# A change to a kernel

A Trainium2 kernel in Tile. Each change is traced through the code before it is run; then its result is given, and at the end why.

## The inputs

From the reference program:

~~~python
D_MODEL = 1024
BATCH = 1
SEQ = 1024
DEPTH = 1
CTX_LEN = 256
GRID_W = 64
HEAD_DIM = 128
N_HEADS_GDN = 4
N_HEADS_RET = 4
W_GDN = N_HEADS_GDN * HEAD_DIM
W_RET = N_HEADS_RET * HEAD_DIM
MIX_WIDTH = W_GDN + W_RET
IN_COLS = 4 * W_GDN + 4 * N_HEADS_GDN + 4 * W_RET
CONV_K = 5
CHUNK = 64
D_FF = ((8 * D_MODEL + 3 * 256 - 1) // (3 * 256)) * 256
ROPE_THETA = 10000.0
ROPE_SEQ_PAIRS = 16
ROPE_ROW_PAIRS = 24
ROPE_COL_PAIRS = 24
HALF = HEAD_DIM // 2
NORM_EPS = 1e-6
HEAD_DIM_2 = 64
ROPE_BASE = 10000.0
EPS = 1e-6
BLK = 128
A_HEADS = 8
A_KV_HEADS = 2
WINDOW = 128
SSM_HEADS = 16
SSM_HEADDIM = 64
SSM_INNER = SSM_HEADS * SSM_HEADDIM
SSM_GROUPS = 2
SSM_STATE = 128
SSM_CONV = 3
SSM_CHUNK = 128
SSM_BC = SSM_GROUPS * SSM_STATE
SSM_XBC = SSM_INNER + 2 * SSM_BC
C_HEADS = 8
C_KV_HEADS = 2
D_FF_2 = 2816
FFN_CONV = 3
A_Q_W = A_HEADS * HEAD_DIM_2
A_KV_W = A_KV_HEADS * HEAD_DIM_2
C_Q_W = C_HEADS * HEAD_DIM_2
C_KV_W = C_KV_HEADS * HEAD_DIM_2
def setup_inputs(seed=0):
    out = dict(first_inputs(seed))
    for name, value in second_inputs(seed + 1).items():
        if name != "x":
            out[name + "_2"] = value
    return out
def setup_inputs(seed=0):
    import zlib
    import numpy as np
    out = dict(_drawn_inputs(seed))
    spreads = {}
    factors = {'gdn_norm_g': 3.543,
     'ret_norm_g': 3.171,
     'ctx_2': 5.016,
     'norm1_2': 4.718,
     'norm2_2': 3.719,
     'a_sink_2': 8.0,
     'ssm_conv_b_2': 8.0,
     'ssm_D_2': 8.0,
     'ssm_norm_2': 7.468,
     'c_q_norm_2': 8.0,
     'c_k_norm_2': 8.0,
     'ffn_conv_b_2': 8.0}
    for name, (base, spread) in spreads.items():
        noise = np.random.default_rng([zlib.crc32(name.encode()), seed]).standard_normal(out[name].shape)
        drawn = base * np.exp(spread * noise) if base else spread * noise
        out[name] = jnp.asarray(drawn.astype(out[name].dtype))
    for name, factor in factors.items():
        out[name] = (out[name] * factor).astype(out[name].dtype)
    return out
~~~

## The kernel

This version passes the check below. Parts that the changes do not touch are left out, as marked.

~~~python
import itertools
from contextlib import ExitStack
import numpy as np
import concourse.bass as bass
import concourse.bacc as bacc
import concourse.tile as tile
from concourse import mybir
from concourse.bass_utils import run_bass_kernel_spmd
F32 = mybir.dt.float32
F32R = mybir.dt.float32r
BF16 = mybir.dt.bfloat16
I32 = mybir.dt.int32
# ... lines 13 to 15 left out
PSUM = bass.MemoryType.PSUM
DRAM = bass.MemoryType.DRAM
P = 128
DM = 1024
KT = DM // P
L = 1024
LC = 256
T = L + LC
NCH = T // P
# ... lines 25 to 35 left out
        self.parts, self.at, self.n = [], {}, 0
    def add(self, name, a):
        a = np.ascontiguousarray(a, dtype=np.float32).reshape(P, -1)
        self.at[name] = (self.n, self.n + a.shape[1])
# ... lines 40 to 112 left out
    return np.ascontiguousarray(t.reshape(2, 8, P, 2, 32).transpose(2, 0, 1, 3, 4), dtype=np.float32)
# ... lines 114 to 155 left out
class Kern:
    def __init__(self, nc, tc, ctx, ins, out, pat, cat, tap=None):
        self.nc, self.tc, self.ctx, self.d, self.out = nc, tc, ctx, ins, out
        self.pat, self.cat, self.taps = pat, cat, tap or {}
        self.pools = {}
        self.bufs = {}
        self.uid = 0
    def pool(self, name, bufs=1, ctx=None, **kw):
        p = (ctx or self.ctx).enter_context(self.tc.tile_pool(name=name, bufs=bufs, reuse_waits="tile", **kw))
        self.pools[name] = p
        return p
    def t(self, pool, shape, tag, dt=F32, bufs=None):
        self.uid += 1
        bufs = self.bufs.get((pool, tag), bufs)
        kw = {} if bufs is None else {"bufs": bufs}
        return self.pools[pool].tile(list(shape), dt, name=f"{tag}_{self.uid}", tag=tag, **kw)
    def tap(self, name, ap):
        if name in self.taps:
            self.nc.sync.dma_start(self.taps[name], ap)
    def pc(self, name):
        a, b = self.pat[name]
        return self.par[:, a:b]
# ... lines 178 to 187 left out
        for _ in range(3):
# ... lines 189 to 213 left out
        nc.scalar.activation(t, x, AF.Tanh, scale=0.5)
        nc.vector.scalar_tensor_tensor(out=out, in0=t, scalar=1.0, in1=x, op0=ALU.add, op1=ALU.mult)
        nc.vector.tensor_scalar(out=out, in0=out, scalar1=0.5, scalar2=None, op0=ALU.mult)
    def weight(self, dram, pool="w", tag="", split=0, into=None):
        nc = self.nc
        r = self.t("w", (P, KT, P), "wr")
        hi, lo = into or (self.t(pool, (P, KT, P), n + tag, F32R) for n in ("wh", "wl"))
        nc.sync.dma_start(r.rearrange("p (m k) c -> p m k c", m=split) if split else r, dram)
        nc.scalar.copy(hi, r)
        nc.vector.tensor_sub(lo, r, hi)
        return hi, lo
    def gemm(self, w, act, n, nk=KT, tag="g"):
        hi, lo = w
        ps = self.t("psum", (P, 512), tag)
        i, last = 0, 3 * nk - 1
        for a, b in ((hi, act[0]), (hi, act[1]), (lo, act[0])):
            for k in range(nk):
                self.nc.tensor.matmul(ps[:, :n], a[:, k], b[:, k], start=i == 0, stop=i == last)
                i += 1
        return ps[:, :n]
    def adaln_head(self, dram, sc, bias, out):
        nc = self.nc
        ps = self.t("psum", (P, 512), "md")
        for m0 in (0, 4, 8, 12):
# ... lines 238 to 247 left out
            for j in range(2):
# ... lines 249 to 253 left out
                for i, m in enumerate(mv):
                    at = 2 * (m0 + m) + j
# ... lines 256 to 265 left out
        ps = self.t("psum", (P, 512), tag)
# ... lines 267 to 275 left out
        ps = self.t("psum", (P, 512), tag)
# ... lines 277 to 280 left out
    def normalise(self, x, n):
        r = self.norm_rows(x, n)
        R = self.rows_bcast(r, n // P)
# ... lines 284 to 292 left out
    def split(self, hi, lo, src):
        self.nc.scalar.copy(hi, src)
        self.nc.vector.tensor_sub(lo, src, hi)
# ... lines 296 to 305 left out
    def H(self):
        return self.t("H", (P, KT, 512), "H", F32R)
    def block1_mixer(self):
# ... lines 309 to 318 left out
        self.mod2 = self.t("const", (P, 32), "mod2")
        self.mod2h = self.t("const", (P, 16, 2), "mod2h")
        ada = self.t("const", (P, 16, 2), "ada1")
        gs = self.t("const", (P, KT, 2), "gs1")
# ... lines 323 to 346 left out
        with ExitStack() as s1:
# ... lines 348 to 353 left out
            A, K, B = self.gdn_gemm, self.gdn_keys, self.gdn_blocks
# ... lines 355 to 401 left out
    def dram(self, name, shape):
        return self.t("dram", shape, name)
    def ab_part(self, act, n, out):
        ps = self.t("psum", (P, 512), "g")
# ... lines 406 to 418 left out
    def rope(self, out, ps, tab, n, scale=1.0):
# ... lines 420 to 445 left out
    def gates(self):
# ... lines 447 to 450 left out
        ps = self.t("psum", (P, 512), "mb")
# ... lines 452 to 454 left out
        pv = ps[:, :160].rearrange("p (c x d h) -> p x d h c", c=NCH, x=2, d=2)
# ... lines 456 to 466 left out
        A = self.t("small", (P, 8), "g_A")
# ... lines 468 to 470 left out
        ps = self.t("psum", (P, 512), "mb")
# ... lines 472 to 489 left out
        ps = self.t("psum", (P, 512), "mb")
# ... lines 491 to 499 left out
        for j, dst in ((1, self.k_d[h]), (2, self.v_d[h]), (0, self.q_d[h]), (3, self.z_d[h])):
# ... lines 501 to 521 left out
        acc = self.t("mix", (P, T + 2), "acc")[:, 0:L]
# ... lines 523 to 527 left out
    def slot(self, n=T, tag="s"):
# ... lines 529 to 543 left out
    def decay(self, h, d, c0, m, rows_first, tag="s"):
# ... lines 545 to 549 left out
        for c in range(n):
            nc.scalar.activation(ch(s, c), ch(s, c), AF.Exp, bias=self.gcol(self.g_nG if rows_first else self.g_G, h, d, c0 + c),
                                 scale=1.0 if rows_first else -1.0)
# ... lines 553 to 592 left out
        ps = self.t("psum", (P, 512), "mb")
# ... lines 594 to 622 left out
    def spill(self, dst, h, j, src, c0=0):
        n = src.shape[1] // P
        self.nc.sync.dma_start(dst[c0:c0 + n, :, h, j].rearrange("c p t -> p c t"), c3(src))
    def gdn_blocks(self, h):
# ... lines 627 to 642 left out
        for j in range(31):
            n = 31 - j
            tp = self.t("mix", (P, 256), "subst")
# ... lines 646 to 653 left out
    def gdn_inverse(self, h):
# ... lines 655 to 657 left out
        for b, m in self.banks():
            for d in range(2):
                n = m * P
                D, DT = self.bd
                for q in range(4):
                    r = slice(32 * q, 32 * q + 32)
                    sl = slice(16 * d + b, 16 * d + b + m)
                    nc.scalar.copy(D[r, :m, r], Dc.rearrange("p (m c) -> p m c", c=32)[r, sl])
                    nc.scalar.copy(DT[r, :m, r], DTc.rearrange("p (m c) -> p m c", c=32)[r, sl])
                def mm(lhs, rhs):
# ... lines 668 to 694 left out
    def gdn_step(self, i, cs, S):
# ... lines 696 to 719 left out
        for d, c in dirs:
            pv = bank("mb")
# ... lines 722 to 821 left out
    def ret_states(self, h):
# ... lines 823 to 832 left out
        for j, (src, dst) in enumerate(((kfm, ktm), (vfm, vtm))):
# ... lines 834 to 836 left out
        R = []
        for d in range(2):
# ... lines 839 to 842 left out
            for i in range(NCH - 1):
# ... lines 844 to 848 left out
                dst = ch(sta, nx - 2) if nx >= 2 else self.t("ret", (P, P), "R")
# ... lines 850 to 856 left out
    def ret_out(self, h):
# ... lines 858 to 898 left out
        nc.vector.tensor_tensor(out=c3(o), in0=c3(o), in1=mu.unsqueeze(2).to_broadcast([P, 8, P]), op=ALU.subtract)
        self.head_out(o, 4 + h, self.rng, z, "r")
    def ret_consts(self):
# ... lines 902 to 904 left out
        nc.vector.tensor_scalar(out=t, in0=self.pc("ret_decay_logit"), scalar1=-1.0, scalar2=None, op0=ALU.mult)
# ... lines 906 to 908 left out
        nc.scalar.activation(gc, lg, AF.Exp, scale=float(P))
        ze = self.t("small", (P, 8), "r_ze")
        for e in range(8):
            nc.scalar.activation(ze[:, e:e + 1], self.cc("colf" if e < 4 else "colb"), AF.Exp, scale=lg[:, e:e + 1])
# ... lines 913 to 915 left out
        nc.vector.tensor_scalar(out=self.gng, in0=self.pc("gdn_norm_g"), scalar1=0.5, scalar2=None, op0=ALU.mult)
        nc.vector.tensor_scalar(out=self.rng, in0=self.pc("ret_norm_g"), scalar1=0.5, scalar2=None, op0=ALU.mult)
    def block_diagonals(self):
        self.bd = []
        for j in range(2):
            b = self.t("mix", (P, 4, P), f"bd{j}")
            self.nc.gpsimd.memset(b, 0.0)
            self.bd.append(b)
    def load_half(self, drams):
        hi, lo = (self.t("H", (P, 4, L), "H", F32R) for _ in range(2))
        for t in range(4):
            r = self.t("w", (P, KT, P), "wr").rearrange("p a b -> p (a b)")
            self.nc.sync.dma_start(r, drams[t])
            self.split(hi[:, t], lo[:, t], r)
        return hi, lo
    def add_to_x(self, ps, g, f, m):
        x = self.xt[f][:, m]
        self.nc.vector.scalar_tensor_tensor(out=x, in0=ps, scalar=g[:, m:m + 1], in1=x, op0=ALU.mult, op1=ALU.add)
    def project_halves(self, ys, w, g, after):
        with ExitStack() as s:
            self.pool("wo", ctx=s)
            for h, y in enumerate(ys):
                load = lambda q: self.weight(w[2 * q:2 * q + 2, :, 4 * h:4 * h + 4].rearrange("m p k c -> p m k c"), split=2,
                                             **({} if h == 0 else {"pool": "wo", "tag": str(q)}))
                act = [tuple(a[:, :, f * 512:f * 512 + 512] for a in y) for f in range(2)]
                mm = lambda ws, m, f: self.add_to_x(self.gemm(tuple(a[:, 4 * (m % 2):4 * (m % 2) + 4] for a in ws), act[f], 512, nk=4), g, f, m)
                if h == 0:
                    for m in range(8):
                        if m % 2 == 0:
                            ws = load(m // 2)
                        for f in range(2):
                            mm(ws, m, f)
                else:
                    ws = [load(q) for q in range(4)]
                    for f in range(2):
                        for m in range(8):
                            mm(ws[m // 2], m, f)
                        after(f)
    def block1_rest(self):
        nc = self.nc
        self.nrm = ExitStack()
        self.nrm_pool(self.nrm, side="right")
        gs = self.t("small", (P, KT), "gs_ffn")
        g2 = self.t("small", (P, KT), "g2_ffn")
        nc.vector.scalar_tensor_tensor(out=gs, in0=self.mod1[:, 16:24], scalar=1.0, in1=self.pc("norm_ffn_g"), op0=ALU.add, op1=ALU.mult)
        hs = []
        self.project_halves(self.yh, self.d["w_out"], self.mod1[:, 0:8], lambda f: hs.append(self.norm_mod(self.xt[f], gs, self.mod1[:, 8:16])))
        for f in range(2):
            self.tap(f"xmid{f}", self.xt[f])
        with ExitStack() as s3:
            self.ffn_pool(s3)
            self.boundary_consts()
            self.ffn(hs, g2, lambda m: self.d["w_ffn_in"][m], lambda m: self.d["w_ffn_in"][NF + m], self.d["w_ffn_out"], None,
                     self.boundary, self.ffn1_extra(g2))
            self.ctx2_scan()
    def ffn1_extra(self, g2):
        yield from self.adaln_dve("ada_tail", self.sc1, "ada_b", 16, range(24, 32), self.mod1, "ffn")
        self.nc.vector.tensor_scalar(out=g2, in0=self.mod1[:, 24:32], scalar1=0.5, scalar2=None, op0=ALU.mult)
        yield from self.adaln_dve("mod_head", self.sc2, "b_mod_2", 0, range(16), self.mod2h, "ffn")
        yield from self.ctx2_norm()
        yield from self.adaln_dve("mod_tail", self.sc2[:, :, 0], "b_mod_2", 16, range(32), self.mod2, "ffn")
# ... lines 977 to 990 stand in the diff
        self.mean_eps(ms, ps[:, 0:4])
        self.rsqrt(r, ms, 4)
        return self.apply_norm(x, self.rows_bcast(r, 4), gs, sh)
    def apply_norm(self, x, R, gs, sh):
        nc = self.nc
        hi, lo = self.H(), self.H()
        for k in range(KT):
            t = self.t("nrm", (P, 512), "nt")
            nc.vector.tensor_tensor(out=t, in0=x[:, k], in1=R, op=ALU.mult)
            nc.scalar.activation(t, t, AF.Identity, bias=sh[:, k:k + 1], scale=gs[:, k:k + 1])
            self.split(hi[:, k], lo[:, k], t)
        return hi, lo
    def ffn(self, hs, g2, w_gate, w_up, w_down, conv, after, extra=()):
        nc = self.nc
        extra = iter(extra)
        groups, at = [], 0
        for n in (4, 4, 4, 4, 2, 4):
            groups.append(range(at, at + n))
            at += n
        for g in groups:
            hid = {m: tuple(self.t("ffn", (P, 2, 512), n, F32R) for n in ("hh", "hl")) for m in g}
            def one(m, fs):
                wg = self.weight(w_gate(m))
                ts = self.ffn_gate(m, [self.gemm(wg, hs[f], 512) for f in fs], conv)
                wu = self.weight(w_up(m))
                for f, t in zip(fs, ts):
                    ps = self.gemm(wu, hs[f], 512)
                    nc.vector.tensor_tensor(out=t, in0=t, in1=ps, op=ALU.mult)
                    self.split(hid[m][0][:, f], hid[m][1][:, f], t)
            first = [] if conv or g is not groups[0] else [g[0], g[1]]
            for f in range(2):
                for m in first:
                    one(m, (f,))
            for m in g:
                if m not in first:
                    one(m, (0, 1))
                for _ in range(2):
                    next(extra, None)
# ... lines 1029 to 1031 left out
            ws = {}
            def out(f, m):
                (wh, wl), o = ws[m // per], (m % per) * n
                ps = self.t("psum", (P, 512), "g")
                i = 0
                for wt, j in ((wh, 0), (wh, 1), (wl, 0)):
# ... lines 1038 to 1040 left out
                nc.vector.scalar_tensor_tensor(out=self.xt[f][:, m], in0=ps, scalar=g2[:, m:m + 1], in1=self.xt[f][:, m],
                                               op0=ALU.mult, op1=ALU.add)
            load = lambda q, **kw: self.weight(w_down[q * per:(q + 1) * per, :, g[0]:g[0] + n].rearrange("m p k c -> p m k c"), split=per, **kw)
            if last:
                own = self.t("H", (P, 4, KT, P), "H", F32R)
                for q in range(8 // per):
                    ws[q] = load(q, into=(own[:, 2 * q], own[:, 2 * q + 1]) if q < 2 else None)
                for f in range(2):
                    for m in range(8):
                        out(f, m)
                    after(f)
            else:
                for q in range(8 // per):
                    ws[q] = load(q)
                    next(extra, None)
# ... lines 1056 to 1058 left out
            if g is groups[-2]:
                for _ in extra:
                    pass
    def ffn_gate(self, m, pss, conv):
        nc = self.nc
        if conv:
            raw = self.t("ffn", (P, L + 2), "craw", bufs=1)
            acc = self.t("ffn", (P, L), "cacc", bufs=2)
            for at in (0, L + 1):
# ... lines 1068 to 1077 left out
        ts = []
        for ps in pss:
# ... lines 1080 to 1097 left out
        ps = self.t("psum", (P, 512), "mb")
# ... lines 1099 to 1107 left out
    def ctx2_norm(self):
        nc = self.nc
        self.hc2_d = [self.t("dram", (P, KT, LC), n) for n in ("hc2h", "hc2l")]
        gs = self.t("small", (P, KT), "gs_c2")
        nc.vector.scalar_tensor_tensor(out=gs, in0=self.mod2h[:, 8:16, 1], scalar=1.0, in1=self.pc("norm1_2"), op0=ALU.add, op1=ALU.mult)
        ps = self.t("psum", (P, 512), "md")
# ... lines 1114 to 1127 left out
        R = self.rows_bcast(r, 2)
# ... lines 1129 to 1143 left out
        self.hT, self.br1 = [], []
    def boundary(self, f):
# ... lines 1146 to 1150 left out
        ps = self.sumsq(self.xt[f], self.fg2)
        ms, m2, r1, r2 = (self.t("small", (P, 4), f"b{n}{f}") for n in ("ms", "m2", "r1", "r2"))
# ... lines 1153 to 1161 left out
    def ctx2_scan(self):
# ... lines 1163 to 1165 left out
        for n, d in zip(("hh", "hl"), self.hc2_d):
            hs = [self.t("ffn", (P, 4, LC), n, F32R) for _ in range(2)]
# ... lines 1168 to 1170 left out
        for t in range(10):
            hi, lo = self.weight(self.d["w2_xbc"][t])
# ... lines 1173 to 1181 left out
    def store_x1(self):
        nc = self.nc
        fg = self.pc("final_g")
        for f in range(2):
            R = self.rows_bcast(self.br1[f], 4)
# ... lines 1187 to 1194 left out
    def wide(self, j):
        hi = self.t("pw", (P, KT, 256), "Wh", F32R)
        lo = self.t("pw", (P, KT, 256), "Wl", F32R)
# ... lines 1198 to 1204 left out
        ps = self.t("psum", (P, 512), "g")[:, :256]
# ... lines 1206 to 1251 left out
        for at in range(0, n * 64, 256):
# ... lines 1253 to 1331 left out
    def proj2_ssm(self):
        nc = self.nc
        self.xs_d = self.dram("xs", (NCH, P, DM))
        self.bt_d = self.dram("bt", (NCH, P, 256))
        self.bf_d = self.dram("bf", (8, P, 2, P))
        self.cf_d = self.dram("cf", (8, P, 2, P))
        n = T + 1
        late = []
        for t in range(12):
            w = self.weight(self.d["w2_xbc"][t])
            raw = self.t("xb", (P, T + 3), "xraw", bufs=1)
            acc = self.t("xb", (P, T + 2), "xacc", bufs=2)
            for at in (0, LC + 1, T + 2):
                nc.gpsimd.memset(raw[:, at:at + 1], 0.0)
            if t < 10:
                nc.sync.dma_start(raw[:, 1:1 + LC], self.xc_d[t])
            else:
                nc.gpsimd.memset(raw[:, 1:1 + LC], 0.0)
            for f in range(2):
                nc.scalar.copy(raw[:, LC + 2 + f * 512:LC + 2 + f * 512 + 512], self.gemm(w, self.hT[f], 512))
                yield
                if f == 0 and late:
                    late.pop()()
            cw = self.pc("conv_w_2")[:, 3 * t:3 * t + 3]
            nc.scalar.activation(acc[:, 0:n], raw[:, 0:n], AF.Identity, bias=self.pc("conv_b_2")[:, t:t + 1], scale=cw[:, 0:1])
            for i in (1, 2):
                nc.vector.scalar_tensor_tensor(out=acc[:, 0:n], in0=raw[:, i:i + n], scalar=cw[:, i:i + 1], in1=acc[:, 0:n], op0=ALU.mult, op1=ALU.add)
            nc.scalar.activation(raw[:, 0:n], acc[:, 0:n], AF.Tanh, scale=0.5)
            nc.vector.scalar_tensor_tensor(out=acc[:, 0:n], in0=raw[:, 0:n], scalar=1.0, in1=acc[:, 0:n], op0=ALU.add, op1=ALU.mult)
            def store(t=t, acc=acc):
                lat = acc[:, LC + 1:T + 1]
                if t >= 8:
                    dst = (self.bf_d if t < 10 else self.cf_d)[:, :, t % 2]
                    nc.sync.dma_start(dst.rearrange("c p t -> p c t"), c3(lat))
                if t >= 10:
                    return
                tm = self.t("xb", (P, T), "xtm", bufs=1)
                self.transposes(acc[:, 0:LC], 2, lambda b, m, ps: nc.scalar.mul(tm[:, 0:LC], ps, 0.5), tag="tp")
                self.transposes(lat, 8, lambda b, m, ps: nc.scalar.mul(tm[:, (2 + b) * P:(2 + b + m) * P], ps, 0.5), tag="tp")
                dst = self.xs_d[:, :, t * P:(t + 1) * P] if t < 8 else self.bt_d[:, :, (t - 8) * P:(t - 7) * P]
                nc.sync.dma_start(dst.rearrange("c p t -> p c t"), c3(tm))
            late.append(store)
        late.pop()()
    def proj2_dt(self):
        nc = self.nc
        wd = self.t("pd", (P, KT, 64), "wdt", F32R)
        wr = self.t("pd", (P, KT, 32), "wdtr")
# ... lines 1379 to 1382 left out
        for at, n, act in ((0, LC, self.hc2), (LC, 512, self.hT[0]), (LC + 512, 512, self.hT[1])):
# ... lines 1384 to 1388 left out
        ps = self.t("psum", (P, 512), "md")
# ... lines 1390 to 1398 left out
        A = self.t("small", (P, 32), "s_A")
# ... lines 1400 to 1417 left out
        self.ar_d = self.dram("ar", (8, 32, P))
# ... lines 1419 to 1426 left out
    def by_head(self, out, x, a, n=16):
        v = lambda y: y.rearrange("p (h d) -> p h d", d=64)
        self.nc.vector.tensor_tensor(out=v(out), in0=v(x), in1=a.unsqueeze(2).to_broadcast([P, n, 64]), op=ALU.mult)
    def attention(self, x, sink):
        nc = self.nc
        win = x == "A"
        self.y_d2[x] = self.dram("yt" + x, (2, 64, 8, L))
        rden_d = self.rd_d[x] = self.dram("rd" + x, (8, L))
        nm = self.t("at", (P, 64), "nm" + x, bufs=1)
        d1 = self.t("at", (P, 64), "d1" + x, bufs=1)
        d2 = self.t("at", (P, 64), "d2" + x, bufs=1)
        for kv in range(2):
            K = self.t("at", (P, 2, T), "K", F32R)
            V = self.t("at", (P, NCH, P), "V", F32R)
            nc.sync.dma_start(K.bitcast(F32), self.k_d2[x][kv])
            nc.sync.dma_start(V.bitcast(F32), self.v_d2[x][kv])
            for b in range(8):
                q = self.t("at", (P, 4, P), "q", F32R)
                nc.sync.dma_start(q.bitcast(F32), self.q_d2[x][b][:, 4 * kv:4 * kv + 4])
                lo, hi = (max(b - 1, 0) * P, min(b + 2, 8) * P) if win else (0, L)
                n = hi - lo
                masks = []
                if win and b > 0:
                    masks.append((0, self.posUb))
                if win and b < 7:
                    masks.append((n - P, self.posLb))
                for p in range(2):
                    h0 = kv * 4 + 2 * p
                    cols = lambda a, j, m=1: a.rearrange("p (h b) -> p h b", b=8)[:, h0 + j:h0 + j + m, b]
                    s2 = self.t("psum", (P, 2, LC), "s2")
                    s1 = []
                    for j in range(2):
                        for i in range(2):
                            nc.tensor.matmul(s2[:, j], q[:, 2 * p + j], K[:, i, 0:LC], start=i == 0, stop=i == 1)
                    for j in range(2):
                        if j == 0 or not win:
                            bank = self.t("psum", (P, L), "s1")
                        s1.append(bank[:, 512 * j:512 * j + n] if win else bank)
                        t = s1[j]
                        for at0 in range(0, n, 512):
                            m = min(512, n - at0)
                            for i in range(2):
                                nc.tensor.matmul(t[:, at0:at0 + m], q[:, 2 * p + j], K[:, i, LC + lo + at0:LC + lo + at0 + m],
                                                 start=i == 0, stop=i == 1 and not masks)
                        for i, (a, mk) in enumerate(masks):
                            nc.tensor.matmul(t[:, a:a + P], self.identb, mk, start=False, stop=i == len(masks) - 1)
                    mn = self.t("at", (P, 4), "mn")
                    nc.vector.tensor_reduce(out=mn[:, 0:2], in_=s2, axis=AX, op=ALU.min)
                    if sink is not None:
                        nc.vector.tensor_tensor(out=mn[:, 0:2], in0=mn[:, 0:2], in1=sink[:, h0:h0 + 2], op=ALU.min)
                    Ps = []
                    for j in range(2):
                        nc.vector.tensor_reduce(out=mn[:, 2 + j:3 + j], in_=s1[j], axis=AX, op=ALU.min)
                        nc.vector.tensor_tensor(out=cols(nm, j), in0=mn[:, j:j + 1], in1=mn[:, 2 + j:3 + j], op=ALU.min)
                        pt = self.t("at", (P, T), "P")
                        nc.scalar.activation(pt[:, 0:LC], s2[:, j], AF.Exp, bias=cols(nm, j), scale=-1.0, accum_out=cols(d1, j))
                        nc.scalar.activation(pt[:, LC:LC + n], s1[j], AF.Exp, bias=cols(nm, j), scale=-1.0, accum_out=cols(d2, j))
                        Ps.append(pt)
                    yield
                    nk = 2 + n // P
                    pts = []
                    for k in range(0, nk, 2):
                        m = min(2, nk - k)
                        tp = self.t("psum", (P, 512), "tp")
                        for e in range(m):
                            for j in range(2):
                                nc.tensor.transpose(ch(tp, 2 * e + j), ch(Ps[j], k + e), self.cc("ident"))
# ... lines 1494 to 1500 stand in the diff
                            nc.tensor.matmul(pv, vk, e[:, 256 * (k % 2):256 * (k % 2) + 256], start=k + i == 0, stop=k == nk - 1 and i == 1)
                    o = self.t("at", (P, 2, P), "o")
                    nc.scalar.copy(o, pv.rearrange("p (h t) -> p h t", t=P))
                    nc.sync.dma_start(self.y_d2[x].rearrange("e p h t -> (e p) h t")[:, h0:h0 + 2, b * P:(b + 1) * P], o)
                    yield
        nc.vector.tensor_add(d1, d1, d2)
        if sink is not None:
            v = lambda a: a.rearrange("p (h b) -> p h b", b=8)
            nc.vector.tensor_tensor(out=v(nm), in0=v(nm), in1=sink.unsqueeze(2).to_broadcast([P, 8, 8]), op=ALU.subtract)
            nc.scalar.activation(nm, nm, AF.Exp)
            nc.vector.tensor_add(d1, d1, nm)
        nc.vector.reciprocal(d1, d1)
        ps = self.t("psum", (P, 512), "tp")
        nc.tensor.transpose(ps[:64, :P], d1, self.cc("ident"))
        rt = self.t("at", (64, P), "rdT", bufs=1)
        nc.scalar.copy(rt, ps[:64, :P])
        nc.sync.dma_start(rden_d.rearrange("h (b t) -> (h b) t", t=P), rt)
    def ssm_states(self):
        nc = self.nc
        self.hin_d = self.dram("hin", (2, 8, P, DM))
        order = ([*range(NCH)], [1, 0] + [*range(NCH - 1, 1, -1)])
        h = [None, None]
        for i in range(NCH - 1):
            for d in range(2):
                c = order[d][i]
                nx = order[d][i + 1]
                x = self.t("s1", (P, DM), "x", bufs=4)
                B = self.t("s1", (P, 256), "B", bufs=4)
# ... lines 1529 to 1531 left out
                hn = self.t("s1", (P, DM), f"h{d}", bufs=3)
                if h[d] is not None:
                    self.by_head(hn, h[d], self.scol(self.s_cd, c, d))
                for g in range(2):
                    ps = self.t("psum", (P, 512), "mb" if d else "md")
                    s = slice(512 * g, 512 * g + 512)
# ... lines 1538 to 1545 left out
    def ssm_out(self):
        nc = self.nc
        self.yb_d = self.dram("yb", (8, P, L))
        for c in range(8):
            x = self.t("s2", (P, DM), "x", bufs=2)
            z = self.t("s2", (P, DM), "z", bufs=2)
            bf = self.t("s2", (P, 2, P), "bf", bufs=2)
            cf = self.t("s2", (P, 2, P), "cf", bufs=2)
# ... lines 1554 to 1556 left out
            hin = [self.t("s2", (P, DM), f"hi{d}", bufs=1) for d in range(2)]
# ... lines 1558 to 1563 left out
            cbs = self.t("s2", (P, 2, P), "cbs", bufs=2)
            nc.scalar.mul(cbs, cb[:, :256].rearrange("p (g t) -> p g t", g=2), 0.25)
            M, xd = [], []
            for d in range(2):
                m = self.t("s2", (P, 16, P), "M", bufs=3)
                nc.sync.dma_start(m.rearrange("p h t -> p (h t)"), self.ar_d[c:c + 1, 16 * d:16 * d + 16].rearrange("c h t -> c (h t)").to_broadcast([P, 2048]))
                nc.vector.tensor_tensor(out=m, in0=m, in1=self.cc("negL" if d else "negU").unsqueeze(1).to_broadcast([P, 16, P]), op=ALU.add)
# ... lines 1571 to 1573 left out
                for g in range(2):
                    nc.vector.tensor_tensor(out=m[:, 8 * g:8 * g + 8], in0=m[:, 8 * g:8 * g + 8], in1=cbs[:, g:g + 1].to_broadcast([P, 8, P]), op=ALU.mult)
                M.append(m)
                t = self.t("s2", (P, DM), f"xd{d}", bufs=2)
                self.by_head(t, x, self.scol(self.s_dt, c + 2, d))
                xd.append(t)
            self.by_head(x, x, self.pc("ssm_D_2"))
            for g in range(2):
                s = slice(512 * g, 512 * g + 512)
                for d in range(2):
                    po = self.t("psum", (P, 512), "r")
                    nc.tensor.matmul(po, cf[:, g], hin[d][:, s], start=True, stop=True)
                    t = self.t("s2", (P, 512), "yo", bufs=2)
# ... lines 1587 to 1593 left out
            nc.vector.tensor_mul(x, x, z)
            ss = self.t("small", (P, 1), "yss", bufs=2)
            r = self.t("small", (P, 1), "ysr", bufs=2)
            nc.scalar.activation(z, x, AF.Square, accum_out=ss)
            nc.vector.tensor_scalar(out=ss, in0=ss, scalar1=1.0 / DM, scalar2=4e-6, op0=ALU.mult, op1=ALU.add)
            self.rsqrt(r, ss, 1)
            nc.scalar.mul(x, x, r[:, 0:1])
            y = self.t("s2", (P, 8, P), "yT", bufs=2)
            self.transposes(x, 8, lambda b, m, ps: nc.scalar.copy(y[:, b:b + m], c3(ps)))
            nc.sync.dma_start(self.yb_d[:, :, c * P:(c + 1) * P].rearrange("k p t -> p k t"), y)
    def gates2(self):
        nc = self.nc
# ... lines 1606 to 1673 stand in the diff
        col = lambda a, k, j: a[:, k, j:j + 1] if n > 1 else a[:, k:k + 1]
        for m in mts:
            r = self.t(rpool, (P, KT, P), "wr" if rpool == "w" else "mvr")
            nc.sync.dma_start(r, self.d[dram][m])
            ps = self.t("psum", (P, 512), "r")
            for j in range(n):
                acc = self.t("small", (P, P), "mv", bufs=2)
                nc.vector.tensor_scalar(out=acc, in0=r[:, 0], scalar1=col(sc, 0, j), scalar2=None, op0=ALU.mult)
                for k in range(1, KT):
                    nc.vector.scalar_tensor_tensor(out=acc, in0=r[:, k], scalar=col(sc, k, j), in1=acc, op0=ALU.mult, op1=ALU.add)
                nc.tensor.matmul(ps[:, j:j + 1], acc, self.cc("ones")[:, 0:1], start=True, stop=True)
            nc.vector.tensor_scalar(out=out[:, m] if n > 1 else out[:, m:m + 1], in0=ps[:, 0:n],
                                    scalar1=self.pc(bias)[:, b0 + m:b0 + m + 1], scalar2=None, op0=ALU.add)
            yield
    def block2_consts(self):
        nc = self.nc
        self.nsink = self.t("const", (P, 8), "nsink")
        nc.vector.tensor_scalar(out=self.nsink, in0=self.pc("a_sink_2"), scalar1=-1.0, scalar2=None, op0=ALU.mult)
        self.y_d2, self.rd_d = {}, {}
    def psum_pool(self, ctx):
        self.pool("psum", space=PSUM, ctx=ctx)
        self.bufs.update({("psum", "g"): 2, ("psum", "mb"): 2, ("psum", "md"): 2, ("psum", "r"): 2})
    def block2_proj(self):
        nc = self.nc
        self.sdpool = ExitStack()
        self.pool("sd", ctx=self.sdpool)
        with ExitStack() as s0:
            self.pool("hcp", ctx=s0)
            with ExitStack() as s:
                self.pool("pw", ctx=s)
                self.bufs.update({("pw", "Wh"): 2, ("pw", "Wl"): 2})
                self.Wkv = [self.wide(j) for j in range(2)]
                self.hc2 = [self.t("hcp", (P, KT, LC), n, F32R) for n in ("hch", "hcl")]
                for a, d in zip(self.hc2, self.hc2_d):
                    nc.sync.dma_start(a.bitcast(F32), d)
                self.store_x1()
                self.nrm.close()
                self.xpool.close()
                self.pool("pj", ctx=s)
                self.bufs.update({("pj", "kvr"): 3, ("pj", "ru"): 2})
                self.proj2_attention()
                self.proj2_z()
            with ExitStack() as s:
                self.pool("pd", ctx=s)
                self.proj2_dt()
# ... lines 1719 to 1760 stand in the diff
            self.xt = [self.t("xp", (P, KT, 512), f"x{f}") for f in range(2)]
# ... lines 1762 to 1774 stand in the diff
                self.ffn_pool(s3)
                self.bufs.update({("ffn", "hh"): 5, ("ffn", "hl"): 5})
                self.ffn(hs, g2, lambda m: self.d["ffn_w_gate_2"][m], lambda m: self.d["ffn_w_up_2"][m], self.d["ffn_w_down_2"], True, self.final)
    def final(self, f):
        nc = self.nc
        g = self.pc("final_norm_2")
        self.tap(f"x2ffn{f}", self.xt[f])
        ps = self.sumsq(self.xt[f])
        ms, r = (self.t("small", (P, 4), f"f{n}{f}") for n in ("ms", "r"))
        self.mean_eps(ms, ps[:, 0:4])
        self.rsqrt(r, ms, 4)
        R = self.rows_bcast(r, 4)
        for k in range(KT):
            t = self.t("nrm", (P, 512), "nt")
            nc.vector.scalar_tensor_tensor(out=t, in0=self.xt[f][:, k], scalar=g[:, k:k + 1], in1=R, op0=ALU.mult, op1=ALU.mult)
            nc.sync.dma_start(self.out[k, :, f * 512:f * 512 + 512], t)
    def run(self):
        self.begin()
        self.block2_consts()
        with ExitStack() as st:
            self.psum_pool(st)
            with ExitStack() as s:
                self.pool("small", ctx=s)
# ... lines 1798 to 1802 left out
def kernel(**inputs):
    i = {n: np.asarray(a) for n, a in inputs.items()}
    arrays = layout(i)
    nc = bacc.Bacc("TRN2", target_bir_lowering=False, num_devices=1)
    ins = {n: nc.dram_tensor("in_" + n, a.shape, F32, kind="ExternalInput").ap() for n, a in arrays.items()}
    out = nc.dram_tensor("out", (KT, P, L), F32, kind="ExternalOutput").ap()
    with tile.TileContext(nc, schedule_with_timeline_sim=True) as tc:
        with ExitStack() as ctx:
            Kern(nc, tc, ctx, ins, out, params(i).at, constants().at).run()
    nc.finalize()
    r = run_bass_kernel_spmd(nc, [{"in_" + n: a for n, a in arrays.items()}], core_ids=[0])
    y = r.results[0]["out"]
    return np.ascontiguousarray(y.reshape(DM, L).T).reshape(1, L, DM)
~~~

## The check

Each version is built for the chip and then run in the instruction-level simulator with its race detector on. The run must end, and the outputs must be finite and agree with the reference within bounds. A version can fail by a data race, a semaphore race, a deadlock, NaN or inf, wrong values, a read of memory that it has not written, or a refusal by the build. The simulator fills memory that was never written with NaN and refuses most reads of bytes that still belong to an earlier tile. Tile gives a tile its slot at its first write; tiles of one tag take their slots in the order in which the code first writes them, while other ready work may be reordered; a deadlock over slots is found when the kernel is built. The race detector takes semaphore waits and drains, with what follows from them, as order. Queue order serves between TensorE's matmuls and transposes, except in the row-tile case below; on another engine it does not order a compute instruction's write after an earlier compute instruction's read, whatever the distance. It also counts as data races, when nothing orders them, two engines on one PSUM bank and 32-partition quadrant, reads included; two matmuls from different row tiles of one tiling mode into one bank and quadrant; and two Pool instructions in which different Q7 cores both read or both write the same 16 partitions, the cores being counted from each operand's start partition. A wait on an engine's compute instruction covers its earlier compute instructions. Most reads of SBUF or PSUM bytes last written under another tensor's name are refused, padding included.

## Change 1, to the kernel above

~~~diff
--- before.py
+++ after.py
@@ -977,14 +977,6 @@
     def ffn_pool(self, ctx):
         self.pool("ffn", ctx=ctx)
         self.bufs.update({("ffn", "hh"): 6, ("ffn", "hl"): 6, ("ffn", "ft"): 3})
-    def project(self, y, w, g, after):
-        with ExitStack() as s3:
-            self.pool("wo", ctx=s3)
-            ws = [self.weight(w[m], pool="wo", tag=str(m)) for m in range(8)]
-            for f in range(2):
-                for m in range(8):
-                    self.add_to_x(self.gemm(ws[m], y[f], 512), g, f, m)
-                after(f)
     def norm_mod(self, x, gs, sh):
         ps = self.sumsq(x)
         ms, r = (self.t("small", (P, 4), f"nm{n}", bufs=2) for n in ("ms", "r"))
@@ -1494,7 +1486,7 @@
                         hi_, lo_ = (self.t("at", (P, 512), e, F32R) for e in ("Ph", "Pl"))
                         self.split(hi_[:, :256 * m], lo_[:, :256 * m], tp[:, :256 * m])
                         pts.append((hi_, lo_))
-                    pv = self.t("psum", (P, 512), "g")[:, :256]
+                    pv = self.t("psum", (P, 512), "pv" if win else "g")[:, :256]
                     for k in range(nk):
                         vk = V[:, k if k < 2 else k + lo // P]
                         for i, e in enumerate(pts[k // 2]):
@@ -1606,68 +1598,63 @@
         self.g_d = self.dram("gt", (24, P, L))
         for m in range(24):
             w = self.weight(self.d["w2_gates"][m])
-            t = self.t("gt", (P, L), "gt", bufs=2)
             for f in range(2):
-                nc.scalar.activation(t[:, f * 512:f * 512 + 512], self.gemm(w, self.hT[f], 512), AF.Tanh, scale=0.5)
-            nc.sync.dma_start(self.g_d[m], t)
-    def load_heads(self, x):
-        nc = self.nc
-        hi, lo = (self.t("H", (P, 4, L), "H", F32R) for _ in range(2))
-        for t in range(4):
-            a, b, r = (self.t("mg", (P, L), n, bufs=2) for n in ("ya", "yb", "yr"))
-            for e in range(2):
-                s = slice(64 * e, 64 * e + 64)
-                nc.sync.dma_start(a[s], self.y_d2[x][0, :, 2 * t + e])
-                nc.sync.dma_start(b[s], self.y_d2[x][1, :, 2 * t + e])
-                nc.sync.dma_start(r[s], self.rd_d[x][2 * t + e:2 * t + e + 1].to_broadcast([64, L]))
-            nc.vector.tensor_add(a, a, b)
-            nc.vector.tensor_mul(a, a, r)
-            self.split(hi[:, t], lo[:, t], a)
+                t = self.t("gt", (P, 512), "gt", bufs=2)
+                nc.scalar.activation(t, self.gemm(w, self.hT[f], 512), AF.Tanh, scale=0.5)
+                nc.sync.dma_start(self.g_d[m][:, f * 512:f * 512 + 512], t)
+                yield
+    def merge2_attention(self):
+        nc = self.nc
+        self.mac_d = [self.dram(f"mac{f}", (8, P, 512)) for f in range(2)]
+        for f in range(2):
+            sl = slice(f * 512, f * 512 + 512)
+            hi, lo = self.H(), self.H()
+            for i, x in enumerate("AC"):
+                for t in range(4):
+                    a, b, r = (self.t("ma", (P, 512), n) for n in ("ya", "yb", "yr"))
+                    for e in range(2):
+                        s = slice(64 * e, 64 * e + 64)
+                        nc.sync.dma_start(a[s], self.y_d2[x][0, :, 2 * t + e, sl])
+                        nc.sync.dma_start(b[s], self.y_d2[x][1, :, 2 * t + e, sl])
+                        nc.sync.dma_start(r[s], self.rd_d[x][2 * t + e:2 * t + e + 1, sl].to_broadcast([64, 512]))
+                    nc.vector.tensor_add(a, a, b)
+                    nc.vector.tensor_mul(a, a, r)
+                    self.split(hi[:, 4 * i + t], lo[:, 4 * i + t], a)
+            for m2 in range(0, 8, 2):
+                ws = [self.weight(self.d[n][m2:m2 + 2].rearrange("m p k c -> p m k c"), split=2) for n in ("w_oa_2", "w_oc_2")]
+                for j in range(2):
+                    m, k = m2 + j, slice(4 * j, 4 * j + 4)
+                    ts = []
+                    for i, x in enumerate((0, 2)):
+                        g = self.t("ma", (P, 512), f"g{i}", bufs=2)
+                        nc.sync.dma_start(g, self.g_d[8 * x + m][:, sl])
+                        y = slice(4 * i, 4 * i + 4)
+                        ps = self.gemm((ws[i][0][:, k], ws[i][1][:, k]), (hi[:, y], lo[:, y]), 512, nk=4)
+                        nc.vector.scalar_tensor_tensor(out=g, in0=g, scalar=1.0, in1=ps, op0=ALU.add, op1=ALU.mult)
+                        ts.append(g)
+                    nc.vector.tensor_add(ts[0], ts[0], ts[1])
+                    nc.sync.dma_start(self.mac_d[f][m], ts[0])
+                    yield
+    def merge2_scan(self, f):
+        nc = self.nc
+        sl = slice(f * 512, f * 512 + 512)
+        g = self.pc("ssm_norm_2")
+        y = self.H(), self.H()
+        for t in range(8):
+            r = self.t("mg", (P, 512), "ybr", bufs=2)
+            nc.sync.dma_start(r, self.yb_d[t][:, sl])
+            nc.scalar.mul(y[0][:, t], r, g[:, t:t + 1])
+            nc.vector.scalar_tensor_tensor(out=y[1][:, t], in0=r, scalar=g[:, t:t + 1], in1=y[0][:, t].bitcast(F32), op0=ALU.mult, op1=ALU.subtract)
+        hi, lo = self.H(), self.H()
+        for m in range(8):
+            t, a = (self.t("mg", (P, 512), n, bufs=3) for n in ("gl", "ac"))
+            nc.sync.dma_start(t, self.g_d[8 + m][:, sl])
+            nc.sync.dma_start(a, self.mac_d[f][m])
+            ps = self.gemm(self.weight(self.d["w_ob_2"][m]), y, 512)
+            nc.vector.scalar_tensor_tensor(out=t, in0=t, scalar=1.0, in1=ps, op0=ALU.add, op1=ALU.mult)
+            nc.vector.tensor_add(t, t, a)
+            self.split(hi[:, m], lo[:, m], t)
         return hi, lo
-    def branch(self, x, m, f, ps, first):
-        nc = self.nc
-        s = slice(f * 512, f * 512 + 512)
-        g = self.t("mg", (P, 512), "gl", bufs=3)
-        nc.sync.dma_start(g, self.g_d[8 * x + m][:, s])
-        dst = self.macc[f][:, m]
-        if first:
-            nc.vector.scalar_tensor_tensor(out=dst, in0=g, scalar=1.0, in1=ps, op0=ALU.add, op1=ALU.mult)
-        else:
-            nc.vector.scalar_tensor_tensor(out=g, in0=g, scalar=1.0, in1=ps, op0=ALU.add, op1=ALU.mult)
-            nc.vector.tensor_add(dst, dst, g)
-    def merge2(self):
-        nc = self.nc
-        self.macc = [self.t("mg", (P, KT, 512), f"m{f}") for f in range(2)]
-        ys = [self.load_heads(x) for x in "AC"]
-        g = self.pc("ssm_norm_2")
-        def load_b(f, hi, lo):
-            for t in range(8):
-                r = self.t("mg", (P, 512), "ybr", bufs=2)
-                nc.sync.dma_start(r, self.yb_d[t][:, f * 512:f * 512 + 512])
-                nc.scalar.mul(hi[:, t], r, g[:, t:t + 1])
-                nc.vector.scalar_tensor_tensor(out=lo[:, t], in0=r, scalar=g[:, t:t + 1], in1=hi[:, t].bitcast(F32), op0=ALU.mult, op1=ALU.subtract)
-            return hi, lo
-        yb = [load_b(0, *(self.t("mg", (P, KT, 512), n, F32R) for n in ("ybh", "ybl")))]
-        for x, y, n in ((0, ys[0], "w_oa_2"), (2, ys[1], "w_oc_2")):
-            for m2 in range(0, 8, 2):
-                wh, wl = self.weight(self.d[n][m2:m2 + 2].rearrange("m p k c -> p m k c"), split=2)
-                for j in range(2):
-                    k = slice(4 * j, 4 * j + 4)
-                    for f in range(2):
-                        s = slice(f * 512, f * 512 + 512)
-                        ps = self.gemm((wh[:, k], wl[:, k]), (y[0][:, :, s], y[1][:, :, s]), 512, nk=4)
-                        self.branch(x, m2 + j, f, ps, x == 0)
-        yb.append(load_b(1, self.H(), self.H()))
-        out = []
-        for f in range(2):
-            for m in range(8):
-                self.branch(1, m, f, self.gemm(self.weight(self.d["w_ob_2"][m]), yb[f], 512), False)
-        for f in range(2):
-            hi, lo = self.H(), self.H()
-            for m in range(8):
-                self.split(hi[:, m], lo[:, m], self.macc[f][:, m])
-            out.append((hi, lo))
-        return out
     def adaln_dve(self, dram, sc, bias, b0, mts, out, rpool):
         nc = self.nc
         n = sc.shape[2] if len(sc.shape) == 3 else 1
@@ -1719,42 +1706,39 @@
     def block2_mixer(self):
         nc = self.nc
         with ExitStack() as s0:
+            self.pool("gt", ctx=s0)
             with ExitStack() as s:
-                self.pool("psum", space=PSUM, ctx=s)
-                self.bufs.update({("psum", "s1"): 2, ("psum", "s2"): 1, ("psum", "tp"): 2, ("psum", "g"): 1})
                 self.pool("at", ctx=s)
-                self.bufs.update({("at", "K"): 1, ("at", "V"): 1, ("at", "q"): 3, ("at", "P"): 5, ("at", "Ph"): 7, ("at", "Pl"): 7,
+                self.bufs.update({("at", "K"): 1, ("at", "V"): 1, ("at", "q"): 2, ("at", "P"): 5, ("at", "Ph"): 7, ("at", "Pl"): 7,
                                   ("at", "o"): 2, ("at", "mn"): 3})
                 self.identb, self.posUb, self.posLb = (self.t("at", (P, P), n, BF16, 1) for n in ("identb", "posUb", "posLb"))
                 nc.scalar.copy(self.identb, self.cc("ident"))
                 for t, n in ((self.posUb, "negU"), (self.posLb, "negL")):
                     nc.scalar.mul(t, self.cc(n), -1.0)
                 self.pool("xb", ctx=s)
-                fill = self.proj2_ssm()
-                for i, _ in enumerate(itertools.chain(self.attention("A", self.nsink), self.attention("C", None))):
-                    if i % 4 == 1:
-                        next(fill, None)
-                for _ in fill:
-                    pass
+                fill = itertools.chain(self.proj2_ssm(), self.gates2(), self.merge2_attention())
+                for x, sink, bufs in (("A", self.nsink, {"s1": 1, "s2": 2, "tp": 2, "pv": 1, "g": 1}), ("C", None, {"s1": 2, "s2": 1, "tp": 2, "g": 1})):
+                    with ExitStack() as sp:
+                        self.pool("psum", space=PSUM, ctx=sp)
+                        self.bufs.update({("psum", n): b for n, b in bufs.items()})
+                        for i, _ in enumerate(self.attention(x, sink)):
+                            if x == "A" and i % 2 == 0:
+                                next(fill)
             self.psum_pool(s0)
-            self.pool("gt", ctx=s0)
+            self.pool("ma", ctx=s0)
             with ExitStack() as s:
                 self.pool("s1", ctx=s)
                 self.ssm_states()
             with ExitStack() as s:
                 self.pool("s2", ctx=s)
                 self.ssm_out()
-            self.gates2()
+            for _ in fill:
+                pass
         self.sdpool.close()
         with ExitStack() as s:
             self.psum_pool(s)
-            with ExitStack() as s1:
-                self.pool("mg", ctx=s1)
-                m = self.merge2()
-            for f in range(2):
-                self.tap(f"mm{f}", m[f][0].bitcast(F32))
-            self.block2_rest(m)
-    def block2_rest(self, m):
+            self.block2_rest()
+    def block2_rest(self):
         nc = self.nc
         with ExitStack() as s2:
             self.pool("xp", ctx=s2)
@@ -1762,13 +1746,18 @@
             for f in range(2):
                 nc.sync.dma_start(self.xt[f], self.x1_d[f])
             self.nrm_pool(s2)
-            self.bufs[("nrm", "acc")] = 1
             g1, gs, g2 = (self.t("small", (P, KT), n) for n in ("g1_2", "gs_ffn2", "g2_ffn2"))
             nc.vector.tensor_scalar(out=g1, in0=self.mod2[:, 0:8], scalar1=0.5, scalar2=None, op0=ALU.mult)
             nc.vector.scalar_tensor_tensor(out=gs, in0=self.mod2[:, 16:24], scalar=1.0, in1=self.pc("norm2_2"), op0=ALU.add, op1=ALU.mult)
             nc.vector.tensor_scalar(out=g2, in0=self.mod2[:, 24:32], scalar1=0.5, scalar2=None, op0=ALU.mult)
             hs = []
-            self.project(m, self.d["w_out_2"], g1, lambda f: hs.append(self.norm_mod(self.xt[f], gs, self.mod2[:, 8:16])))
+            with ExitStack() as s3:
+                self.pool("mg", ctx=s3)
+                ys = [self.merge2_scan(f) for f in range(2)]
+                for f in range(2):
+                    for m in range(8):
+                        self.add_to_x(self.gemm(self.weight(self.d["w_out_2"][m]), ys[f], 512), g1, f, m)
+                    hs.append(self.norm_mod(self.xt[f], gs, self.mod2[:, 8:16]))
             for f in range(2):
                 self.tap(f"x2mid{f}", self.xt[f])
             with ExitStack() as s3:
~~~

### Trace

1. The diff in order.
 - `project` is removed, and with it pool "wo" in block 2.
 - `attention` takes `pv` from tag "pv" for branch A and from "g" for branch C.
 - `gates2` becomes a generator. Its "gt" tile shrinks to (P,512), it stores half rows of `g_d`, and it yields after each.
 - `load_heads`, `branch` and `merge2` go. `merge2_attention` (pool "ma", DRAM `mac0`/`mac1`, two H tiles per f) and `merge2_scan` (pool "mg", four H tiles per f) replace them.
 - `block2_mixer` opens "gt" early, drops q to 2 buffers, opens one PSUM pool per branch, chains three fill generators, opens "ma", and drains the fill after `ssm_out`.
 - `block2_rest` calls `merge2_scan(f)` for both f, then projects with `w_out_2`, streaming weights. The override of ("nrm","acc") goes.

2. PSUM banks in each scope.
 - Branch A: s1 is (P,1024) fp32, 2 banks × 1; s2 is 1 bank × 2; tp 2, pv 1, g 1. The sum is 8.
 - Branch C: s1 4, s2 1, tp 2, g 1, also 8.
 - For A, `bank` is taken only at j=0 and holds both heads' halves, so one s1 buffer is one tile per p. Its readers are the min reductions and the two Exp activations, all before the next p's tile. Both scopes fit.

3. Does a fill generator keep a PSUM tile across a pool's close? `attention("A")` yields 2·8·2·2 = 64 times, so `next(fill)` runs 32 times. `proj2_ssm` yields 12·2 = 24 times. Call 25 runs its last `late.pop()()` and yields gates2 m=0, f=0. Call 32 yields m=3, f=1. Each gemm result is consumed by its activation before the yield, and `self.pools["psum"]` is looked up at each call. The "xb" tiles are all traced before "xb" closes. Nothing crosses.

4. Are the scan's inputs complete before `ssm_states`? `xs_d`, `bt_d`, `bf_d` and `cf_d` are all stored by call 25. Gates m=4..23 and `merge2_attention` run after `ssm_out`. `g_d` is created at call 25 and its 48 half rows are traced before `merge2_attention` reads `g_d[8*x+m][:, sl]`. `y_d2` and `rd_d` of both branches are written by then.

5. Indices of `merge2_attention`. With f=1, i=1, t=3 the heads are 6 and 7 and the H row is 7. `y` is rows 4..7 and the weight slice `k` is 4j..4j+3 with nk=4. The weights hold (m k) with m=2, so j picks the right half. The first source (x=0) uses `w_oa_2`, the second (x=2) `w_oc_2`, as in the removed loop. Two weight pairs are live at once, which needs two wh and two wl buffers. In `ffn`'s last group n=4 and `split=per` over KT=8 gives per=2, so four pairs load, two into `own`; the other two stay in "w" through both f. So "w" has at least two of each tag. This holds.

6. `merge2_scan` arithmetic: `y` is g·yb split in hi and lo; `t` is (gate+1)·ps plus `mac`. That equals the old `macc` sum, and g1 still carries 0.5. Operands are SBUF or one PSUM input on VectorE, which is legal.

7. How many H tiles must be live at once? First writes in code order in `block2_rest`:
 - scan(0): y0h, y0l, then hl0h, hl0l.
 - scan(1): y1h, y1l, then hl1h, hl1l.
 - then the projection of f=0, whose gemms read hl0, and `norm_mod(f=0)`.
 
 hl0's last reader is the f=0 projection, traced after all of scan(1). y1 is read by all eight gemms of scan(1), while hl1 is first written at m=0. So hl0 (2), y1 (2) and hl1 (2) overlap: six tiles of 16 KiB.

8. Does tag H have six slots? Its buffer count is in left-out lines, so a bound comes from the passing version. Its "mg" pool held m0 and m1 (32 KiB), ya/yb/yr (3·2·4 = 24), ybr (4), ybh and ybl (32) and gl (2·3 = 6): 98 KiB. "w" held at least 2·4 + 2·4 + 4 = 20 KiB by step 5. Six H slots are 96 KiB. The sum is 98+20+96 = 214 KiB, before parameters, constants, `mod2` and "small". The Trainium skill's SBUF page gives about 208 KiB usable per partition. So H has at most five slots. The change touches no H count. The old code fits four: ys took four, and f=0 of the scan output was put in "mg" instead of H.

9. Can reordering free hl0 in time? With four slots:
 - y1 takes y0's slots after scan(0)'s m=7 gemm; hl0 holds the other two.
 - scan(1), m=0: the gemm, the `t` update and the add run. `self.split(hi[:, 0], ...)` needs a slot that only y1 or hl0 can give.
 - y1 is released only after the m=7 gemm. "gl" has 3 buffers: t of m=0, 1, 2 wait for their splits, so t of m=3 gets no slot and its load DMA cannot start.
 - Then ps of m=3 has no reader that can run, and ps of m=4 holds the second "g" bank. The m=5 gemm has no "g" slot.
 - The f=0 projection gemms use the same tag "g" and come after m=7 in first-write order, so they cannot pass. hl0 is never released.
 
 With five slots hi gets the fifth and the copy runs, but `tensor_sub` into lo still lacks a slot and still reads t. The same cycle closes.

10. Does an earlier place block in the same way? `merge2_attention` takes H tiles once gates2's gemms end, which release hT. Its f=0 and f=1 pairs make four, and the f=0 pair is fully consumed before f=1's last work. `norm_mod(f=0)` after its projection finds hl0 free. Only scan(1) asks for too many.

11. Space: attention gains 4 KiB for "gt" and loses 2 for q. During "s2" the sum is 4+14 against 0 for the old "gt", which had been open there with 8, so growth is 10 KiB. The total cannot be formed from the printed lines, so a refusal for space stays a lesser possibility.

12. Weighing: PSUM, indices, DRAM order and fill order hold. The demand for six H tiles against at most five slots does not depend on timing, and the "gl" and "g" tags keep the releasing gemms behind the blocked split. The forecast is a slot deadlock found at the build.

Verdict before the run: it deadlocks (chance of passing: 6 in 100).

### Result

The version deadlocked.

~~~text
DeadlockException: Deadlock detected!
Tile gl_5187_29126 (needed by I-29128, InstDMACopy from kernel.py::1651) is waiting for a slot of tag 'gl' of pool 'mg' (bufs=3); all of that tag's slots are held by gl_5169_29009, gl_5175_29048, gl_5181_29087.
Tile H_5167_29007 (needed by I-29046, InstTensorCopy from kernel.py::294) is waiting for a slot of tag 'H' of pool 'H' (bufs=4); all of that tag's slots are held by H_5107_28659, H_5108_28660, H_5157_28973, H_5158_28974.
Tile ac_5206_29244 (needed by I-29246, InstDMACopy from kernel.py::1652) is waiting for a slot of tag 'ac' of pool 'mg' (bufs=3); all of that tag's slots are held by ac_5188_29127, ac_5194_29166, ac_5200_29205.
Tile wh_5214_29287 (needed by I-29290, InstTensorCopy from kernel.py::222) is waiting for a slot of tag 'wh' of pool 'w' (bufs=2); all of that tag's slots are held by wh_5202_29209, wh_5208_29248.
Tile g_5204_29214 (needed by I-29215, InstMatmult from kernel.py::231) is waiting for a slot of tag 'g' of pool 'psum' (bufs=2); all of that tag's slots are held by g_5192_29136, g_5198_29175.
Tile wr_5221_29353 (needed by I-29356, InstDMACopy from kernel.py::221) is waiting for a slot of tag 'wr' of pool 'w' (bufs=2); all of that tag's slots are held by wr_5213_29286, wr_5217_29321.
If the tiles on a line above must be live at the same time, raise bufs= for their tag or give some of them another tag.
  line 1798, in kernel: with tile.TileContext(nc, schedule_with_timeline_sim=True) as tc:
~~~

## Trying a fix

Step 9 found this, in its four-slot case: the message gives tag H bufs=4. H_5167, the first hi of `merge2_scan(1)`, waits on H_5107/H_5108 (scan 0's output) and H_5157/H_5158 (scan 1's y). The f=0 projection must precede scan(1), and both norms must follow it.

~~~diff
--- before.py
+++ after.py
@@ -1754,8 +1754,9 @@
             with ExitStack() as s3:
                 self.pool("mg", ctx=s3)
-                ys = [self.merge2_scan(f) for f in range(2)]
                 for f in range(2):
+                    y = self.merge2_scan(f)
                     for m in range(8):
-                        self.add_to_x(self.gemm(self.weight(self.d["w_out_2"][m]), ys[f], 512), g1, f, m)
+                        self.add_to_x(self.gemm(self.weight(self.d["w_out_2"][m]), y, 512), g1, f, m)
+                for f in range(2):
                     hs.append(self.norm_mod(self.xt[f], gs, self.mod2[:, 8:16]))
             for f in range(2):
~~~

Each scan and its projection now need four H tiles, all released before the next half needs them: y1 follows y0, and hl1 follows hl0 after the f=0 projection. The norm pairs then replace y1 and hl1, giving exactly four live tiles. No buffer is added. The remaining risk is a fault that the deadlock hid: a race in the new merge. It does not show in the printed lines, so passing is favoured. Chance of passing: 85 in 100.

The patched version passed the check.

The build confirms that four `H` slots suffice, and the patched version passed in the simulator with its race detector (not on a chip). The patch cures the fault without more buffers. "must precede scan(1)" is too strong: scan 1's inputs may load earlier. Given up in code order: those loads before the f=0 projection, and half 0's norm before the f=1 projection.

## Why change 1 failed

The deciding rule is that tiles of one tag are first written in code order, which is stated for Tile: a reader that would free a slot cannot pass a blocked write when its own tiles come later under another tag whose earlier tiles wait behind that write. Before the change, `merge2` kept both halves' sums in pool "mg" as `m0` and `m1` and split them to `H` only after all branch gemms, so every gemm that reads a scan's inputs came, in code order, before the first `H` write of a scan result.

On a chip. The build stops while the instructions are being ordered, so no program exists and nothing reaches a chip.

The trace in hindsight. Step 9 decided it, on the six live tiles counted in step 7. The message bears out its chain, and its four-slot case is the real one.

False in step 11: "against 0 for the old "gt"". The old pool held 2·4 = 8 KiB, so 4+14 against 8 gives the growth of 10 KiB that the step then states.

Step 8 had to bound the left-out `H` count at five; the message says 4. Step 5's inferred minimum of two weight buffers matches `wh` at 2. Step 10's release of `hT` rests partly on left-out lines. The patched version has the same pools, tile shapes and buffer counts and it built, which answers the doubt about space.

To carry over. When per-half stages are regrouped so that all results are produced before any is consumed, count the tiles of the shared tag live at each first write, inputs included. Then check whether the reader that would free a slot sits behind the blocked write, through another tag's order or through what it reads.
